# A change to a kernel

A Trainium2 kernel in raw Bass. Each change is traced through the code before it is run; then its result is given, and at the end why.

## The inputs

From the reference program:

~~~python
D_MODEL = 1024
BATCH = 1
SEQ = 256
DEPTH = 4
N_MIXERS = 3
EPS = 1e-6
SB_HEAD_DIM = 64
SB_HEADS = D_MODEL // SB_HEAD_DIM
Q_BLOCK = 128
CHUNK = 128
SG_WIDTH = D_MODEL
SG_GROUPS = 8
SG_HEAD_DIM = SG_WIDTH // SG_GROUPS
SSM_GROUP = 16
SSM_GROUPS = D_MODEL // SSM_GROUP
SSM_STATE = 64
DT_MIN = 1e-3
DT_MAX = 1e-1
D_FF = 2816
CONV_K = 3
N_A = (DEPTH + 2) // 3
N_B = (DEPTH + 1) // 3
N_C = DEPTH // 3
DEPTH_2 = 1
GRID_W = 64
CTX_LEN = 256
ROPE_THETA = 10000.0
V_HEAD_DIM = 128
QK_NOPE_DIM = 128
QK_ROPE_DIM = 64
Q_LORA_RANK = 256
KV_LORA_RANK = 256
MLA_HEADS = D_MODEL // (2 * V_HEAD_DIM)
MLA_WIDTH = MLA_HEADS * V_HEAD_DIM
QK_HEAD_DIM = QK_NOPE_DIM + QK_ROPE_DIM
HGRN_KEY_DIM = 128
HGRN_VAL_DIM = 128
HGRN_HEADS = D_MODEL // (2 * HGRN_VAL_DIM)
HGRN_WIDTH = HGRN_HEADS * HGRN_KEY_DIM
CHUNK_2 = 64
MIX_WIDTH = MLA_WIDTH + HGRN_HEADS * HGRN_VAL_DIM
IN_COLS = sum(IN_SIZES)
D_FF_2 = -(-8 * D_MODEL // (3 * 256)) * 256
_drawn_inputs = setup_inputs
def setup_inputs(seed=0):
    out = dict(first_inputs(seed))
    for name, value in second_inputs(seed + 1).items():
        if name != "x":
            out[name + "_2"] = value
    return out
def setup_inputs(seed=0):
    import zlib
    import numpy as np
    out = dict(_drawn_inputs(seed))
    spreads = {}
    factors = {'sg_norm_g': 2.915,
     'ssm_lam_re': 8.0,
     'ssm_log_dt': 2.725,
     'ssm_b_re': 3.581,
     'ssm_b_im': 3.573,
     'ssm_c_re': 3.613,
     'ssm_c_im': 3.474,
     'ffn_conv_b': 4.426,
     'ctx_2': 4.007,
     'g_norm_mix_2': 3.686,
     'g_norm_ffn_2': 3.736,
     'g_q_norm_2': 8.0,
     'w_uq_2': 2.977,
     'g_kv_norm_2': 8.0,
     'lb_fwd_2': 7.446,
     'lb_bwd_2': 8.0,
     'g_hgrn_norm_2': 8.0}
    for name, (base, spread) in spreads.items():
        noise = np.random.default_rng([zlib.crc32(name.encode()), seed]).standard_normal(out[name].shape)
        drawn = base * np.exp(spread * noise) if base else spread * noise
        out[name] = __import__('jax').numpy.asarray(drawn.astype(out[name].dtype))
    for name, factor in factors.items():
        out[name] = (out[name] * factor).astype(out[name].dtype)
    return out
~~~

## The kernel

This version passes the check below. Parts that the changes do not touch are left out, as marked.

~~~python
from contextlib import ExitStack
import numpy as np
import concourse.bass as bass
from concourse import mybir
F32 = mybir.dt.float32
R32 = mybir.dt.float32r
BF16 = mybir.dt.bfloat16
ALU = mybir.AluOpType
ACT = mybir.ActivationFunctionType
AX = mybir.AxisListType
P = 128
T = 256
D = 1024
KT = D // P
EPS = 1e-6
UNIT = 2048
RING = 3
FF = 2816
FT = FF // P
HEADS = 16
PLAN = [("qkv", 12), ("wo", 4), ("ffn", 33), ("sg", 8), ("wo", 4), ("ffn", 33), ("ssm", 4),
        ("mod", 8), ("glu", 8), ("ffn", 33), ("qkv", 12), ("wo", 4), ("ffn", 33),
        ("in2", 14), ("wo", 4), ("ffn", 33)]
STARTS = [sum(n for _, n in PLAN[:i]) for i in range(len(PLAN) + 1)]
# ... lines 25 to 31 stand in the diff
    for m, n in MODS:
        if s >= m:
            s += n
# ... lines 35 to 40 stand in the diff
    first, second, whole = slice(0, CH // 2), slice(CH // 2, CH), slice(0, CH)
    return ((first, whole), (second, second)) if d == 0 else ((first, first), (second, whole))
def vector_columns():
    at, n = {}, 0
    for name, k in (("norm_g", 4 * 2 * KT), ("final_norm_g", KT), ("sg_norm_g", KT), ("ssm_d", KT),
                    ("conv", 4 * 2 * FT * 4), ("b_mod", 6 * KT), ("g_mix", KT), ("g_ffn", KT),
                    ("g_q", 2), ("g_kv", 2), ("lb_fwd", 8), ("lb_bwd", 8), ("g_on", 1),
                    ("g_final", KT), ("c", 2 * KT), ("eps", 1),
# ... lines 49 to 54 left out
CI, CNU, CNO, CON, CMK, CTR, CRT, CTB, CRO = 0, 128, 256, 384, 512, 640, 768, 832, 896
NCST = 960
QHEADS = 4
NOPE, ROPE = 128, 64
# ... lines 59 to 62 left out
class Tally:
    def __init__(self):
# ... lines 65 to 67 left out
        self.norm = 0
        self.op = 0
        self.up = 0
# ... lines 71 to 73 left out
        self.xn = 0
        self.normed = 0
        self.wide = 0
        self.free = 0
def program(nc, wst, mst, crow, vec, cst, xin, sgw, sgb, sbc, ctxin, ropes, out):
    with ExitStack() as ctx:
# ... lines 80 to 85 left out
        wlo = sb("wlo", [P, RING, UNIT], R32)
        XH = sb("XH", [P, KT, 2 * T], R32)
        XL = sb("XL", [P, KT, 2 * T], R32)
        HH = sb("HH", [P, 2, T], R32)
        HL = sb("HL", [P, 2, T], R32)
        XT = sb("XT", [P, KT, T])
        AR = sb("AR", [P, 20480])
        VEC = sb("VEC", [P, NVEC])
        CST = sb("CST", [P, NCST])
# ... lines 95 to 97 left out
        MODV = sb("MODV", [P, 6 * KT, 2])
        MODG = sb("MODG", [P, 2, KT, 2])
        SM = sb("SM", [P, 512])
        PS = ctx.enter_context(nc.psum_tensor("PS", [P, 8, 512], F32))
        def ar(off, *shape):
            n = int(np.prod(shape))
            v = AR[:, off:off + n]
# ... lines 105 to 109 left out
        ident, negU, negones, ones = (CST[:, o:o + P] for o in (CI, CNU, CNO, CON))
        tril = CST[:, CTR:CTR + P]
        rt = CST[:, CRT:CRT + 64]
        def vcol(name, i):
            return VEC[:, VC[name] + i:VC[name] + i + 1]
# ... lines 115 to 120 stand in the diff
        SQ = ar(2048, KT, T)
        CA = ar(4096, 2, 2, T)
        SG = ar(5120, 2, T)
        HID = ar(5632, 2, T)
        RMS = SM[:, 0:T]
        RSTD = SM[:, T:2 * T]
        RSTX = AR[:, 1280:1536]
        B0 = 6144
        XN = ar(B0, KT, T)
        RMSC, RCOL = SM[:, 248:250], SM[:, 250:252]
        QK = ar(B0, 2 * KT, T)
        V = ar(B0 + 4096, 2, D)
# ... lines 133 to 137 left out
        GV = ar(B0, 2, D)
# ... lines 139 to 142 left out
        GJ = ar(B0 + 8192, 2, D)
# ... lines 144 to 181 left out
        CT = ar(8192, KT, T)
# ... lines 183 to 189 left out
        RT = [AR[0:64, MW + 2560:MW + 3584], AR[0:64, 4096:5120]]
        CB = [ar(o, 4, T) for o in (16384, 2048)]
        CA1 = [ar(o, 4, T) for o in (17408, 8192)]
        W1, W2, W3 = AR[:, 3072:4096], AR[:, 4096:5120], AR[:, 18432:19456]
        M64 = VEC[:, VC["conv"]:VC["conv"] + 512]
# ... lines 195 to 200 left out
        MX, NMX, PSM, PRS = (SM[:, 8 * i:8 * i + 8] for i in range(4))
        LBD = SM[:, 32:48].rearrange("p (d h r) -> p d h r", d=2, h=4)
        LBM, LBS, LBV, OML = (SM[:, 48 + 8 * i:56 + 8 * i].rearrange("p (d h) -> p d h", d=2) for i in range(4))
        EL = [SM[:, 80 + 16 * d:96 + 16 * d].rearrange("p (h c) -> p h c", c=4) for d in range(2)]
        names = ["const_in", "vec_in", "x_in", "sg_in", "s5_in", "w_hi", "w_lo", "w_used", "pp_taken",
                 "sq_ready", "norm_sum", "rms_ready", "rstd_ready", "xn_ready", "op_hi", "op_lo", "conv0",
                 "conv1", "silu_ready", "hid_ready", "hh_ready", "hl_ready", "x_in2", "gain_in", "square", "square_sum", "col_sum", "rmsc_ready",
                 "rcol_ready", "diag_ready", "row_sum", "rstd_row", "conv2", "gu_ready", "y_out", "acc_taken", "acc_ready", "setup",
                 "zc_ready", "ex_ready", "ln_ready", "sp_ready", "wb_ready", "sc_ready", "c_ready", "o_ready",
                 "gss_ready", "grms_ready", "grstd_ready", "gvn_ready", "mix_ready", "gs_ready", "gtril",
                 "gy_ready", "glu_sig", "glu_mul", "link", "s5_step", "s5_dt", "s5_den", "s5_bt", "s5_set", "s5_c2", "s5_k0",
# ... lines 212 to 218 stand in the diff
                 "d1_ready", "e1_ready", "e2_ready", "qk_ready", "kwt", "kwt_out", "s0_sum", "s_ready",
                 "at_sum", "kd_sum", "at_out", "kd_out", "su_sum", "h_out", "h_sq", "h_sum", "h_rms", "h_y"]
        S = {n: sem(n) for n in names}
        w_loaded = [sem(f"w_loaded{i}") for i in range(RING)]
        block = ctx.enter_context(nc.Block())
        @block.sync
        def _(sp):
# ... lines 226 to 245 left out
            def loads(u0, u1):
                n = (u1 - u0) // RING if not any(u0 <= u + RING < u1 for u in RAW_USED) else 0
                if n > 1:
                    with sp.Fori(0, n) as it:
# ... lines 250 to 254 left out
            def late(n):
                if n < 2:
                    if n == 0:
                        sp.wait_ge(S["col_sum"], 1)
                elif n == 8:
                    sp.wait_ge(S["acc_taken"], 12)
                    sp.wait_ge(S["col_sum"], 7)
                elif n > 9 or n < 8:
                    sp.wait_ge(S["ml_used"], n - 1)
# ... lines 264 to 269 stand in the diff
                + [ATT1 + 7, ATT1 + 15, IN0 + RING, UNITS + 1]
            for a, b in zip(cuts, cuts[1:]):
                if a in (ATT0 + 7, ATT1 + 7):
# ... lines 273 to 281 left out
        def _(act):
            t = Tally()
            def split_hi(s, it=None):
                u, r = unit_of(s), s % RING
                step = 0 if it is None else it
                act.wait_ge(w_loaded[u % RING], 16 * (u // RING + 1) + 16 * step)
                if s >= RING:
                    act.wait_ge(S["w_used"], unit_of(s - RING) + 1 + RING * step)
                act.activation(whi[:, r, :], raw[:, u % RING, :], ACT.Copy).then_inc(S["w_hi"], 1)
            def ahead(u):
                while t.s < limit(u) and t.s <= split_index(u) + 2:
                    split_hi(t.s)
# ... lines 294 to 296 left out
            def squares(ready, src=XT):
                for mp in range(4):
                    ready(mp)
                    act.activation(SQ[:, 2 * mp:2 * mp + 2, :], src[:, 2 * mp:2 * mp + 2, :], ACT.Square)\
                        .then_inc(S["sq_ready"], 1)
            def rms():
                act.wait_ge(S["norm_sum"], t.norm + 1)
# ... lines 304 to 309 stand in the diff
                    act.wait_ge(S["xn_ready"], t.xn + 1)
                    t.xn += 1
                    if shift is None:
                        act.activation(XH[:, k, at:at + T], XN[:, k, :], ACT.Copy).then_inc(S["op_hi"], 1)
                    else:
                        sh = MODV[:, shift[0] + k, shift[1]:shift[1] + 1]
                        act.activation(XH[:, k, at:at + T], XN[:, k, :], ACT.Identity, bias=sh)\
                            .then_inc(S["op_hi"], 1)
                t.op += KT
            def fresh(i, ready):
                for mp in range(4):
                    ready(mp)
                    for k in (2 * mp, 2 * mp + 1):
                        act.activation(XH[:, k, 0:T], XT[:, k, :], ACT.Identity, scale=vcol("norm_g", i * KT + k))\
                            .then_inc(S["op_hi"], 1)
# ... lines 325 to 327 left out
            def scales():
                ahead(t.u)
                act.wait_ge(S["col_sum"], t.free + 1)
# ... lines 331 to 336 stand in the diff
                    act.wait_ge(S["normed"], t.normed + 2 * mp + 2)
                squares(ready)
                t.normed += KT
            def residual(i=None):
# ... lines 341 to 347 left out
                if i is None:
                    squares(ready)
                else:
                    fresh(i, ready)
            def ffn(layer, conv=True, aside=None, tail=None, then=None):
                u0, q0, up0, hid0 = t.u, t.pp, t.up, t.hid
                def up(j, it=None):
                    k = 0 if it is None else it
                    u = u0 + 2 + 3 * (j // 2 - 1) + j % 2 if j >= 2 else u0 + j
                    if conv:
                        act.wait_ge(S["pp_taken"], q0 + j + 1 + 2 * k)
                        for i in range(2):
                            c = VC["conv"] + (layer * FT + j) * 8 + 4 * i
                            w2 = VEC[:, c + 2:c + 3] if it is None else VEC[:, bass.ds(it * 16 + c + 2, 1)]
                            cb = VEC[:, c + 3:c + 4] if it is None else VEC[:, bass.ds(it * 16 + c + 3, 1)]
                            a = act.activation(CA[:, j % 2, i, :], UA[:, j % 2, i, :], ACT.Identity, bias=cb, scale=w2)
                        a.then_inc(S["conv0"], 1)
                        act.wait_ge(S["conv2"], up0 + j + 1 + 2 * k)
                        act.activation(SG[:, j % 2, :], CA[:, j % 2, 1, :], ACT.Silu).then_inc(S["silu_ready"], 1)
                    else:
                        act.wait_ge(S["w_used"], u + 1 + 3 * k)
                        act.activation(SG[:, j % 2, :], PS[:, 4 + (q0 + j) % 2, T:2 * T], ACT.Silu)\
                            .then_inc(S["silu_ready"], 1)
                def hidden(h, it=None):
                    k = 0 if it is None else it
                    act.wait_ge(S["hid_ready"] if conv else S["pp_taken"], (up0 if conv else q0) + 2 * h + 2 + 2 * k)
                    if h > 0:
                        act.wait_ge(S["w_used"], u0 + 2 + 3 * h + 3 * k)
                    act.activation(HH[:, :, :], HID, ACT.Copy).then_inc(S["hh_ready"], 1)
                if conv:
                    scales()
                act.preload_act_table(ACT.Silu)
                for j in range(2):
# ... lines 381 to 396 stand in the diff
                    up(2 * n + j)
                hidden(n)
                split_hi(s1 + 2)
# ... lines 400 to 407 left out
                if then is None:
                    squares(ready)
                else:
                    fresh(then, ready)
                t.u += 1
                t.pp += FT
                t.up += FT
                t.hid += FT // 2
            def silu_row(n):
                act.wait_ge(S["c_in"], 16 * n)
                act.activation(CROW, CROW, ACT.Silu).then_inc(S["c_row"], 1)
            def attention(i):
# ... lines 420 to 426 left out
                act.wait_ge(S["rcol_ready"], t.free)
# ... lines 428 to 438 left out
                n0 = t.att
                for p in range(10):
                    if p < 8:
                        act.wait_ge(S["zc_ready"], n0 + p + 1)
                        act.activation(EX[:, p % 2, :], ZC[:, p % 2, :], ACT.Exp).then_inc(S["ex_ready"], 1)
                        act.wait_ge(S["ex_ready"], n0 + p + 1)
                        act.activation(LN[:, p % 2, :], EX[:, p % 2, :], ACT.Ln, bias=1.0)\
                            .then_inc(S["ln_ready"], 1)
                    if 1 <= p < 9:
                        r = (p - 1) % 3
                        act.wait_ge(S["c_ready"], n0 + p)
                        act.activation(WB[:, (p - 1) % 2, :].rearrange("p (a b) -> p a b", a=2),
                                       PS[:, 2 * r:2 * r + 2, 0:384], ACT.Exp).then_inc(S["wb_ready"], 1)
                    if p >= 2:
                        act.wait_ge(S["o_ready"], n0 + p - 1)
                        act.activation(XH[:, p - 2, T:2 * T], PS[:, 6 + p % 2, 0:T], ACT.Copy)\
                            .then_inc(S["op_hi"], 1)
# ... lines 456 to 458 left out
            def gating(i):
                scales()
                act.wait_ge(S["rcol_ready"], t.free)
# ... lines 462 to 480 left out
                for n in range(4):
                    act.wait_ge(S["gy_ready"], n + 1)
                    act.activation(XH[:, 2 * n:2 * n + 2, T:2 * T], GU[:, 2 * n:2 * n + 2, :], ACT.Copy)\
                        .then_inc(S["op_hi"], 1)
# ... lines 485 to 492 left out
            def sines():
                for i, tab in enumerate((TS, TC)):
                    act.wait_ge(S["s5_angle"], i + 1)
                    act.activation(tab, tab, ACT.Sin, scale=-6.283185).then_inc(S["s5_table"], 1)
                act.activation(SIN1, PH, ACT.Sin, scale=6.283185).then_inc(S["s5_table"], 1)
                act.activation(COS1, COS1, ACT.Sin, scale=-6.283185).then_inc(S["s5_table"], 1)
# ... lines 499 to 505 left out
            def state_space(i):
# ... lines 507 to 519 left out
                for b in range(4):
# ... lines 521 to 524 left out
                    act.activation(XH[:, 2 * b:2 * b + 2, T:2 * T], y, ACT.Copy).then_inc(S["op_hi"], 1)
# ... lines 526 to 539 left out
            def last_mixer():
# ... lines 541 to 585 left out
                def decays(d, part):
                    b, mid = CB[d], GL[d][:, 1]
                    if part == 0:
                        act.wait_ge(S["d1_ready"], d + 1)
                        act.activation(KA[d], mid, ACT.Exp, scale=-1.0).then_inc(S["e1_ready"], 1)
# ... lines 591 to 597 left out
                    if part == 2:
                        act.activation(GL[d][:, 0], GL[d][:, 0], ACT.Exp, scale=-1.0).then_inc(S["e2_ready"], 1)
# ... lines 600 to 622 left out
                scale = float(NOPE + ROPE) ** -0.5
                act.activation(QN, PS[:, 0:2, :].rearrange("p a (b c) -> p (a b) c", b=2), ACT.Copy, scale=scale)\
                    .then_inc(S["q_out"], 1)
                act.activation(QR[0:64], PS[0:64, 2:4, :].rearrange("p a (b c) -> p (a b) c", b=2), ACT.Copy,
                               scale=scale).then_inc(S["q_out"], 1)
# ... lines 628 to 670 left out
                a.then_inc(S["op_hi"], 1)
# ... lines 672 to 676 left out
                for b in range(2):
                    act.wait_ge(S["h_sum"], b + 1)
                    act.activation(W3[:, 512 * b:512 * b + 512], PS[:, 2 + b, :], ACT.Sqrt, bias=vcol("eps", 0),
                                   scale=1.0 / P).then_inc(S["h_rms"], 1)
                for b in range(2):
                    act.wait_ge(S["h_y"], 3 + b)
                    act.activation(XH[:, 4 + 2 * b:6 + 2 * b, 0:T],
                                   W1[:, 512 * b:512 * b + 512].rearrange("p (h t) -> p h t", h=2), ACT.Copy)\
                        .then_inc(S["op_hi"], 1)
                t.op += 3
                residual()
            def landed(mp):
# ... lines 689 to 691 left out
                if mp == 2:
                    split_hi(0)
# ... lines 694 to 696 left out
            act.dma_start(CROW, crow).then_inc(S["c_in"], 16)
# ... lines 698 to 700 left out
            ffn(0, then=2)
# ... lines 702 to 705 left out
            ffn(1, then=4)
            state_space(5)
            ffn(2, then=6)
            act.dma_start(CROW, crow).then_inc(S["c_in"], 16)
# ... lines 710 to 720 stand in the diff
            norm((3 * KT, 0))
            ffn(0, conv=False)
            rms()
        @block.vector
        def _(dve):
            t = Tally()
            def split_lo(s, it=None):
                u, r = unit_of(s), s % RING
                step = 0 if it is None else it
                dve.wait_ge(S["w_hi"], s + 1 + RING * step)
                dve.tensor_tensor(wlo[:, r, :], raw[:, u % RING, :], whi[:, r, :].bitcast(F32), ALU.subtract)\
                    .then_inc(S["w_lo"], 1)
            def ahead(u):
                while t.s < limit(u) and t.s <= split_index(u) + 2:
                    split_lo(t.s)
# ... lines 736 to 738 left out
            def low(dst, src, hi, n):
                dve.wait_ge(S["op_hi"], n)
                dve.tensor_tensor(dst, src, hi.bitcast(F32), ALU.subtract).then_inc(S["op_lo"], 1)
            def rstd():
                dve.wait_ge(S["rms_ready"], t.norm + 1)
                dve.reciprocal(RSTX, RMS).then_inc(S["rstd_ready"], 1)
                dve.wait_ge(S["rstd_ready"], t.norm + 1)
                t.norm += 1
            def norm(g, src=XT, shift=None, at=0):
                rstd()
                for k in range(KT + 1):
                    if k < KT:
                        dve.scalar_tensor_tensor(XN[:, k, :], src[:, k, :], g(k), RSTX,
                                                 ALU.mult, ALU.mult).then_inc(S["xn_ready"], 1)
                    if k >= 1:
                        m = k - 1
                        if shift is None:
                            low(XL[:, m, at:at + T], XN[:, m, :], XH[:, m, at:at + T], t.op + k)
                        else:
                            dve.wait_ge(S["op_hi"], t.op + k)
                            sh = MODV[:, shift[0] + m, shift[1]:shift[1] + 1]
                            dve.scalar_tensor_tensor(XL[:, m, at:at + T], XN[:, m, :], sh,
                                                     XH[:, m, at:at + T].bitcast(F32), ALU.add, ALU.subtract)\
                                .then_inc(S["op_lo"], 1)
                t.op += KT
            def fresh_low(i, k):
                dve.wait_ge(S["op_hi"], t.op + k + 1)
                dve.scalar_tensor_tensor(XL[:, k, 0:T], XT[:, k, :], vcol("norm_g", i * KT + k),
                                         XH[:, k, 0:T].bitcast(F32), ALU.mult, ALU.subtract).then_inc(S["op_lo"], 1)
            def scales():
                ahead(t.u)
                dve.wait_ge(S["rmsc_ready"], t.free + 1)
                dve.reciprocal(RCOL, RMSC).then_inc(S["rcol_ready"], 1)
                dve.wait_ge(S["rcol_ready"], t.free + 1)
# ... lines 773 to 782 stand in the diff
                                         RSTD.unsqueeze(1).broadcast_to([P, 2, T]), ALU.mult, ALU.mult)\
                    .then_inc(S["pp_taken"], 1)
                t.u += 1
                t.pp += 1
            def norm_stream(name):
                rstd()
                for k in range(KT):
                    dve.scalar_tensor_tensor(XT[:, k, :], XT[:, k, :], vcol(name, k), RSTX, ALU.mult, ALU.mult)\
# ... lines 791 to 794 left out
            def modulated(n, bank):
                dve.wait_ge(S["mod_sum"], n + 1)
                dve.tensor_tensor(MODV[:, 16 * n:16 * n + 16, :].rearrange("p (q c) r -> p q c r", c=4),
# ... lines 798 to 801 left out
            def modulated_gain(i):
                r = 1 if i else 2
                sc = MODV[:, (3 * i + 1) * KT:(3 * i + 2) * KT, 0:r]
                name = ("g_mix", "g_ffn")[i]
# ... lines 806 to 813 stand in the diff
                    w = ML[n % 2][:, j * D:(j + 1) * D]
# ... lines 815 to 825 stand in the diff
                ahead(t.u - 1)
                for mp in range(4):
                    used(t.u)
# ... lines 829 to 837 left out
            def ffn(layer, conv=True, aside=None, then=None):
                u0, q0, up0, hid0 = t.u, t.pp, t.up, t.hid
                def take(j, it=None):
                    k = 0 if it is None else it
                    u = u0 + 2 + 3 * (j // 2 - 1) + j % 2 if j >= 2 else u0 + j
                    bank = PS[:, 4 + (q0 + j) % 2, :].rearrange("p (a b) -> p a b", a=2)
                    dve.wait_ge(S["w_used"], u + 1 + 3 * k)
                    dve.tensor_tensor(UA[:, j % 2], bank, RSTD.unsqueeze(1).broadcast_to([P, 2, T]), ALU.mult)\
                        .then_inc(S["pp_taken"], 1)
                def up(j, it=None):
                    k = 0 if it is None else it
                    bank = PS[:, 4 + (q0 + j) % 2, :].rearrange("p (a b) -> p a b", a=2)
                    if conv:
                        dve.wait_ge(S["conv0"], up0 + j + 1 + 2 * k)
                        for back in (1, 2):
                            for i in range(2):
                                c = VC["conv"] + (layer * FT + j) * 8 + 4 * i + 2 - back
                                w = VEC[:, c:c + 1] if it is None else VEC[:, bass.ds(it * 16 + c, 1)]
                                y = CA[:, j % 2, i, back:T]
                                ins = dve.scalar_tensor_tensor(y, UA[:, j % 2, i, 0:T - back], w, y, ALU.mult, ALU.add)
                            if back == 1:
                                ins.then_inc(S["conv1"], 1)
                                dve.wait_ge(S["conv1"], up0 + j + 1 + 2 * k)
                            else:
                                ins.then_inc(S["conv2"], 1)
                        dve.wait_ge(S["silu_ready"], up0 + j + 1 + 2 * k)
                        dve.tensor_tensor(HID[:, j % 2, :], CA[:, j % 2, 0, :], SG[:, j % 2, :], ALU.mult)\
                            .then_inc(S["hid_ready"], 1)
                    else:
                        if j >= 2 and j % 2 == 0:
                            dve.wait_ge(S["hl_ready"], hid0 + j // 2 + k)
                        dve.wait_ge(S["silu_ready"], up0 + j + 1 + 2 * k)
                        dve.tensor_tensor(HID[:, j % 2, :], bank[:, 0, :], SG[:, j % 2, :], ALU.mult)\
                            .then_inc(S["pp_taken"], 1)
                def hidden(h, it=None):
                    k = 0 if it is None else it
                    dve.wait_ge(S["hh_ready"], hid0 + h + 1 + k)
                    dve.tensor_tensor(HL[:, :, :], HID, HH[:, :, :].bitcast(F32), ALU.subtract)\
                        .then_inc(S["hl_ready"], 1)
                if conv:
                    scales()
                for j in range(2):
                    if conv:
                        take(j)
# ... lines 882 to 899 stand in the diff
                        take(2 * n + j)
                    split_lo(s1 + j)
                    up(2 * n + j)
                hidden(n)
                split_lo(s1 + 2)
# ... lines 905 to 907 left out
                for mp in range(4):
# ... lines 909 to 912 left out
                    if conv:
                        x = XT[:, 2 * mp:2 * mp + 2, :]
                        ins = dve.tensor_tensor(x, PS[:, mp, :].rearrange("p (a b) -> p a b", a=2), x, ALU.add)
                    else:
                        for m in (2 * mp, 2 * mp + 1):
                            ins = dve.scalar_tensor_tensor(XT[:, m, :], PS[:, mp, (m % 2) * T:(m % 2 + 1) * T],
                                                           MODV[:, 5 * KT + m, 0:1], XT[:, m, :],
                                                           ALU.mult, ALU.add)
                    ins.then_inc(S["acc_taken"], 1)
                    if then is not None:
                        for k in (2 * mp, 2 * mp + 1):
                            fresh_low(then, k)
                if then is not None:
# ... lines 926 to 930 left out
                t.up += FT
                t.hid += FT // 2
            def attention(i):
                scales()
                late = 0 if i == 1 else 8
# ... lines 936 to 941 stand in the diff
                    ahead(t.u)
                    late_rows(late + 4 + n)
                    t.u += 1
                    t.pp += 1
                if late:
                    late_sums()
                n0 = t.att
                for p in range(10):
                    r = p % 3
                    if p < 8:
                        dve.wait_ge(S["sc_ready"], n0 + p + 1)
# ... lines 953 to 955 left out
                        dve.wait_ge(S["ln_ready"], n0 + p + 1)
# ... lines 957 to 959 left out
                    if p >= 2:
                        low(XL[:, p - 2, T:2 * T], PS[:, 6 + p % 2, 0:T], XH[:, p - 2, T:2 * T], t.op + p - 1)
# ... lines 962 to 990 left out
            def gating(i):
# ... lines 992 to 1001 left out
                for c in range(2):
                    dve.tensor_tensor_reduce(GJ[:, c, :], GV[:, c, :], GV[:, c, :], 1.0, 0.0, ALU.mult, ALU.add,
                                             SM[:, c:c + 1]).then_inc(S["gss_ready"], 1)
                dve.wait_ge(S["grms_ready"], 1)
                dve.reciprocal(SM[:, 4:6], SM[:, 2:4]).then_inc(S["grstd_ready"], 1)
# ... lines 1007 to 1036 left out
            def link(ins):
                links[0] += 1
                ins.then_inc(S["link"], 1)
                dve.wait_ge(S["link"], links[0])
            def state_space(i):
# ... lines 1042 to 1058 left out
                def products(s):
# ... lines 1060 to 1072 left out
                    dve.tensor_tensor(wk[2], wk[2], wk[3], ALU.subtract).then_inc(S["v_ready"], 1)
                    dve.wait_ge(S["v_ready"], s + 1)
                def scans(s):
# ... lines 1076 to 1097 left out
                    if c == 0:
                        dve.wait_ge(S["jump_parts"], qd + 1)
                        dve.tensor_tensor(JRE[:, c8], JA[:, c8], JB[:, c8], ALU.subtract).then_inc(S["jump"], 1)
# ... lines 1101 to 1142 left out
            def last_mixer():
# ... lines 1144 to 1146 left out
                dve.tensor_tensor(LBD[:, :, :, 1], raw_lb[:, :, :, 1], LBM, ALU.subtract).then_inc(S["lb_d"], 1)
# ... lines 1148 to 1155 left out
                for i, (c, r, g) in enumerate(((CKV, RC, "g_kv"), (CQ, RQ, "g_q"))):
# ... lines 1157 to 1159 left out
                    dve.reciprocal(r, r).then_inc(S["crinv"], 1)
# ... lines 1161 to 1185 left out
                def context_sums(d, part):
# ... lines 1187 to 1199 left out
                    if part == 1:
                        dve.tensor_tensor(RS[d], RS[d], GL[d][:, 1], ALU.subtract).then_inc(S["scan_r"], 1)
# ... lines 1202 to 1329 left out
                dve.wait_ge(S["op_hi"], t.op + 1)
                for k in range(4):
                    ins = dve.tensor_tensor(XL[:, k, 0:T], QN[:, k, :], XH[:, k, 0:T].bitcast(F32), ALU.subtract)
                ins.then_inc(S["op_lo"], 1)
# ... lines 1334 to 1352 left out
                for mp in range(4):
                    ahead(t.u)
                    used(t.u)
                    for m in (2 * mp, 2 * mp + 1):
                        b = PS[:, 4 + t.pp % 2, (m % 2) * T:(m % 2 + 1) * T]
                        ins = dve.scalar_tensor_tensor(XT[:, m, :], b, MODV[:, 2 * KT + m, 0:1], XT[:, m, :],
# ... lines 1359 to 1364 left out
            dve.tensor_copy(IDB[:, :], ident).then_inc(S["setup"], 1)
            dve.tensor_copy(MKB[:, :], CST[:, CMK:CMK + P]).then_inc(S["setup"], 1)
            dve.wait_ge(S["gain_in"], 16)
            for k in range(KT):
                if k == 4:
                    split_lo(0)
# ... lines 1371 to 1378 left out
            dve.reciprocal(DEN, DEN).then_inc(S["s5_den"], 1)
            attention(1)
            ffn(0, then=2)
            gating(3)
            ffn(1, then=4)
# ... lines 1384 to 1393 stand in the diff
            norm(mod_gain(1, 0), XT, (3 * KT, 0))
            ffn(0, conv=False)
            norm_stream("g_final")
        @block.tensor
        def _(pe):
# ... lines 1399 to 1406 left out
            def x(k, a=0, b=T):
                return XH[:, k, a:b], XL[:, k, a:b]
# ... lines 1409 to 1416 left out
            def modulation_turned(n, bank):
                pe.wait_ge(S["mod_rows"], n + 1)
                rows = ident.rearrange("p (q r) -> p q r", r=32)[:, :, 0:2]
# ... lines 1420 to 1428 left out
            def operand(first, k, per=1):
                if first and k % per == 0:
                    pe.wait_ge(S["op_lo"], t.op + k // per + 1)
# ... lines 1432 to 1456 left out
            def scale_sums(unit, m, k):
                if (unit, m, k) == (0, 1, 3):
                    pe.wait_ge(S["square_sum"], t.free + 1)
                    for c in range(2):
                        for i in range(2):
                            mm = pe.matmul(PS[:, 6, c:c + 1], SQ[:, i, c * P:(c + 1) * P], ones[:, 0:1],
                                           start=(i == 0), stop=(i == 1))
                    mm.then_inc(S["col_sum"], 1)
                if (unit, m, k) == (1, 0, 3):
                    pe.wait_ge(S["diag_ready"], t.free + 1)
                    for c in range(2):
                        mm = pe.matmul(PS[:, 6, T + c * P:T + (c + 1) * P], ones, DG[:, c * P:(c + 1) * P],
# ... lines 1469 to 1474 stand in the diff
                    mm = pe.matmul(PS[:, 6, 0:T], ones, SQ[:, k, :], start=(k == 0), stop=(k == KT - 1))
                if mp == 3:
                    mm.then_inc(S["norm_sum"], 1)
                    t.norm += 1
# ... lines 1479 to 1482 left out
            def ffn(aside=None, free=True, then=True):
                u0, q0, hid0 = t.u, t.pp, t.hid
                def up(j, it=None):
                    k = 0 if it is None else it
                    u = u0 + 2 + 3 * (j // 2 - 1) + j % 2 if j >= 2 else u0 + j
                    if q0 + j >= 2:
                        pe.wait_ge(S["pp_taken"], q0 + j - 1 + 2 * k)
                    pe.wait_ge(S["w_lo"], split_index(u) + 1 + 3 * k)
                    slot = split_index(u) % RING
                    for m in range(2):
                        for kt in range(KT):
                            operand(it is None and j == 0 and m == 0, kt)
                            mm = product(PS[:, 4 + (q0 + j) % 2, m * T:(m + 1) * T],
                                         w(slot, kt * 256 + m * P, kt * 256 + m * P + P),
                                         x(kt), kt == 0, kt == KT - 1)
                            if free and it is None:
                                scale_sums(j, m, kt)
                    mm.then_inc(S["w_used"], 1)
# ... lines 1501 to 1538 left out
            def attention():
# ... lines 1540 to 1545 left out
                n0 = t.att
                kw = dict(skip_group_check=True)
                for p in range(10):
                    if p < 8:
                        r = p % 3
                        if p >= 3:
                            pe.wait_ge(S["wb_ready"], n0 + p - 2)
# ... lines 1553 to 1563 left out
                    if 1 <= p < 9:
                        r = (p - 1) % 3
                        pe.wait_ge(S["sp_ready"], n0 + p)
# ... lines 1567 to 1573 left out
                    if p >= 2:
                        h = p - 2
                        pe.wait_ge(S["wb_ready"], n0 + h + 1)
                        if h >= 2:
                            pe.wait_ge(S["op_lo"], t.op + h - 1)
# ... lines 1579 to 1605 left out
            def last_mixer():
# ... lines 1607 to 1613 left out
                def unit(kind, first=False):
# ... lines 1615 to 1800 left out
                pe.wait_ge(S["op_lo"], t.op + 1)
                for part in range(2):
                    for n in range(2):
# ... lines 1804 to 1807 left out
                        for k in range(4 * part, 4 * part + 4):
                            if part and n == 0 and k % 2 == 0:
                                pe.wait_ge(S["op_lo"], t.op + k // 2)
# ... lines 1811 to 1844 left out
            def state_space():
# ... lines 1846 to 1869 left out
                def outputs(s):
# ... lines 1871 to 1886 left out
                    for kk in range(2):
                        for i, (cm, cn, x5) in enumerate(((CRE, C2RE, 0), (CRE, C2RE, 2), (CIM, C2IM, 1), (CIM, C2IM, 3))):
# ... lines 1889 to 1912 left out
            ffn()
            gating()
            ffn()
# ... lines 1916 to 1926 stand in the diff
            ffn(free=False, then=False)
        @block.gpsimd
        def _(pool):
            links = [0]
            def link(ins):
                links[0] += 1
                ins.then_inc(S["s5_step"], 1)
                pool.wait_ge(S["s5_step"], links[0])
# ... lines 1935 to 2040 left out
            for s in range(8):
                (c, qd), wk = step5(s), W5[s % 2]
                tc, ts = (AR[:, B0 + o + 512 * qd:B0 + o + 512 * qd + 512] for o in (12288, 10240))
# ... lines 2044 to 2048 left out
def unit_pairs(w, pairs=None):
    k, n = w.shape
    return w.reshape(k // P, P, n // 256, 256).transpose(2, 1, 0, 3).reshape(n // 256, P, -1)
def unit_ffn(w_a, w_g, w_down):
    both = np.stack([w_a.reshape(D, FT, P), w_g.reshape(D, FT, P)], axis=2).reshape(D, FT * 2 * P)
    up, down = unit_pairs(both), w_down.reshape(FT // 2, 2, P, D).transpose(0, 2, 1, 3).reshape(FT // 2, P, -1)
    order = [up[0:2]]
    for h in range(1, FT // 2):
        order += [up[2 * h:2 * h + 2], down[h - 1:h]]
    return np.concatenate(order + [down[-1:]])
def fm(v):
    return v.reshape(-1, P).T
def kernel(**inputs):
    import numpy as _np
# ... lines 2063 to 2065 left out
    a = {k: _np.asarray(v) for k, v in inputs.items()}
    ffn = [unit_ffn(a["ffn_w_up"][i][:, :FF], a["ffn_w_up"][i][:, FF:], a["ffn_w_down"][i]) for i in range(4)]
    glu = _np.stack([a["ssm_w_glu"][0][:, :D].reshape(D, KT, P), a["ssm_w_glu"][0][:, D:].reshape(D, KT, P)],
                    axis=2).reshape(D, 2 * D)
    sg = a["sg_w_in"][0]
# ... lines 2071 to 2076 stand in the diff
              unit_pairs(a["sb_w_qkv"][1]), unit_pairs(a["sb_w_o"][1]), ffn[3]]
    win, wuq, wukv = a["w_in_2"][0], a["w_uq_2"][0], a["w_ukv_2"][0]
    col = lambda i, n: unit_pairs(win[:, i:i + n])
    rows = lambda w: w.reshape(-1, P, w.shape[1]).transpose(1, 0, 2).reshape(P, -1)
    uq = wuq.reshape(256, 4, 192)
    uq = _np.concatenate([uq[:, :, :NOPE].reshape(256, -1), uq[:, :, NOPE:].reshape(256, -1)], axis=1)
    ukv = wukv.reshape(256, 4, 2, P).transpose(0, 2, 1, 3).reshape(256, D)
    stream += [col(256, 256), col(0, 256), col(2112, 512), col(2624, 512),
               _np.concatenate([rows(win[:, 512:576]), rows(uq)], axis=1)[None], rows(ukv)[None],
               col(576, 512), col(1600, 512), col(1088, 512),
               unit_pairs(a["w_out_2"][0]), unit_ffn(a["w_up_2"][0], a["w_gate_2"][0], a["w_down_2"][0])]
    stream.append(_np.zeros((1, P, UNIT), _np.float32))
    stream = _np.concatenate(stream)
    cw, cb = a["ffn_conv_w"], a["ffn_conv_b"]
    taps = _np.concatenate([cw, cb[:, None]], axis=1).reshape(4, 4, 2, FT, P)
    taps = taps.transpose(4, 0, 3, 2, 1).reshape(P, -1)
    lb = lambda v: v.reshape(2, 4, P).transpose(2, 1, 0).reshape(P, 8)
    pairs = lambda v: v.reshape(32, P).T
    vec = _np.concatenate([
        fm(a["norm_g"].reshape(-1)), fm(a["final_norm_g"]), fm(a["sg_norm_g"][0]), fm(a["ssm_d"][0]), taps,
# ... lines 2097 to 2099 left out
        _np.stack([fm(a["c_2"][0]), fm(a["c_ctx_2"])], axis=2).reshape(P, 2 * KT),
        _np.full((P, 1), EPS, _np.float32),
        pairs(a["ssm_lam_re"][0].reshape(-1)), pairs(a["ssm_lam_im"][0].reshape(-1)),
        pairs(_np.repeat(a["ssm_log_dt"][0], 64))], axis=1)
# ... lines 2104 to 2139 left out
~~~

## The check

Each version is built for the chip and then run in the instruction-level simulator with its race detector on. The run must end, and the outputs must be finite and agree with the reference within bounds. A version can fail by a data race, a semaphore race, a deadlock, NaN or inf, wrong values, a read of memory that it has not written, or a refusal by the build. The simulator fills memory that was never written with NaN and refuses most reads of bytes that still belong to an earlier tile.

## Change 1, to the kernel above

~~~diff
--- before.py
+++ after.py
@@ -25,7 +25,7 @@
 UNITS = STARTS[-1]
 MODS = (STARTS[7], 8),
 ATT0, ATT1 = STARTS[0], STARTS[10]
-LATE = tuple(range(8, 16)) + tuple(range(8))
+LATE = tuple(range(8, 16)) + (16,) + tuple(range(8))
 def split_index(u):
     return u - sum(min(max(u - m, 0), n) for m, n in MODS)
 def unit_of(s):
@@ -35,6 +35,8 @@
     return s
 def is_mod(u):
     return any(m <= u < m + n for m, n in MODS)
+def parts(n, cut):
+    return [(i, min(i + 2, n)) for i in range(0, n, 2)] if cut else [(0, n)]
 def step5(s):
     return s % 2, s // 2
 def quarters(d):
@@ -115,6 +117,7 @@
         SCP = SM[:, 256:512].rearrange("p (k s) -> p k s", s=32)
         MROW = AR[:, 2048:2560]
         CROW = AR[:, 0:D]
+        CSS, CRMS, CINV = (AR[:, 1840 + 2 * i:1842 + 2 * i] for i in range(3))
         ML = AR[:, 2048:4096], AR[:, 4096:6144]
         UA = ar(0, 2, 2, T)
         DG = AR[:, 1024:1280]
@@ -212,7 +215,7 @@
                  "s5_angle", "s5_table", "s5_xb", "s5_turned", "s5_b", "bu_ready", "bu_mult",
                  "v_ready", "scan_ready", "rot_ready", "x5_ready", "jump", "jump_parts", "y5_ready", "y5_sum",
                  "gelu5", "silu_c", "scp_nil", "mod_rows", "mod_sum", "mod_vec", "ctx_in", "mod_gain",
-                 "c_in", "c_row", "ml_in0", "ml_in1", "ml_used",
+                 "c_in", "c_row", "ctx_sq", "ctx_rms", "ctx_inv", "ctx_diag", "ctx_row", "ml_in0", "ml_in1", "ml_used",
                  "normed", "wide_taken", "csq", "csum", "crms", "crinv", "cnormed", "kv_part", "q_out", "rot",
                  "roped", "mla_s", "mla_mx", "mla_p", "mla_pn", "mla_t", "mla_pt", "mla_o", "mla_om", "lb_d",
                  "lb_e", "hg_ready", "sig_ready", "f_ready", "lf_ready", "scan_r", "exp_r", "kw_ready",
@@ -264,6 +267,9 @@
                 sp.dma_start(ML[n % 2], mst[LATE[n]]).then_inc(S[f"ml_in{n % 2}"], 16)
             def loads_late(u0, n0):
                 for k in range(8):
+                    if k == 0 and n0:
+                        late(n0)
+                        n0 += 1
                     load(u0 + k, 0)
                     late(n0 + k)
             cuts = [RING, ATT0 + 7, ATT0 + 15] + sorted([m + RING for m, _ in MODS] + [m + n + RING for m, n in MODS])\
@@ -304,6 +310,14 @@
                 act.activation(RMS, PS[:, 6, 0:T], ACT.Sqrt, bias=vcol("eps", 0), scale=1.0 / D)\
                     .then_inc(S["rms_ready"], 1)
                 t.norm += 1
+            def context_high(p):
+                if p > 3:
+                    return
+                for k in (2 * p, 2 * p + 1):
+                    act.wait_ge(S["xn_ready"], t.xn + 1)
+                    t.xn += 1
+                    act.activation(XH[:, k, T:2 * T], XN[:, k, :], ACT.Identity, bias=MODV[:, k, 1:2])\
+                        .then_inc(S["op_hi"], 1)
             def norm(shift=None, at=0):
                 rms()
                 for k in range(KT):
@@ -331,6 +345,9 @@
                 act.activation(RMSC, PS[:, 6, 0:2], ACT.Sqrt, bias=vcol("eps", 0), scale=1.0 / D)\
                     .then_inc(S["rmsc_ready"], 1)
                 t.free += 1
+                if t.free == 8:
+                    act.wait_ge(S["ctx_sq"], 2)
+                    act.activation(CRMS, CSS, ACT.Sqrt, bias=vcol("eps", 0), scale=1.0 / D).then_inc(S["ctx_rms"], 1)
             def norm_stream():
                 rms()
                 def ready(mp):
@@ -381,16 +398,17 @@
                     ahead(u0 + j)
                     up(j)
                 hidden(0)
-                if aside:
-                    aside()
                 n = FT // 2 - 1
                 s1 = t.s
-                with act.Fori(0, n - 1) as it:
-                    for j in range(2):
-                        split_hi(s1 + j, it)
-                        up(2 + j, it)
-                    split_hi(s1 + 2, it)
-                    hidden(1, it)
+                for p, (b, e) in enumerate(parts(n - 1, aside)):
+                    if aside:
+                        aside(p)
+                    with act.Fori(0, e - b) as it:
+                        for j in range(2):
+                            split_hi(s1 + 3 * b + j, it)
+                            up(2 + 2 * b + j, it)
+                        split_hi(s1 + 3 * b + 2, it)
+                        hidden(1 + b, it)
                 s1 += 3 * (n - 1)
                 for j in range(2):
                     split_hi(s1 + j)
@@ -710,11 +728,8 @@
             attention(7)
             act.dma_start(CT, ctxin).then_inc(S["ctx_in"], 16)
             act.dma_start(RP[0:64], ropes).then_inc(S["ctx_in"], 16)
-            def context():
-                act.wait_ge(S["ctx_in"], 32)
-                squares(lambda mp: None, CT)
-                norm((0, 1), T)
-            ffn(3, aside=context)
+            ffn(3, aside=context_high)
+            t.op += KT
             norm_stream()
             norm((0, 0))
             last_mixer()
@@ -773,10 +788,18 @@
                 for c in range(2):
                     ins = dve.tensor_scalar(DG[:, c * P:(c + 1) * P], ident, RCOL[:, c:c + 1], None, ALU.mult)
                 ins.then_inc(S["diag_ready"], 1)
+                if t.free == 7:
+                    dve.wait_ge(S["ctx_rms"], 1)
+                    dve.reciprocal(CINV, CRMS).then_inc(S["ctx_inv"], 1)
                 dve.wait_ge(S["row_sum"], t.free + 1)
                 dve.tensor_copy(RSTD, PS[:, 6, T:2 * T]).then_inc(S["rstd_row"], 1)
                 dve.wait_ge(S["rstd_row"], t.free + 1)
                 t.free += 1
+                if t.free == 8:
+                    dve.wait_ge(S["ctx_inv"], 1)
+                    for c in range(2):
+                        ins = dve.tensor_scalar(DG[:, c * P:(c + 1) * P], ident, CINV[:, c:c + 1], None, ALU.mult)
+                    ins.then_inc(S["ctx_diag"], 1)
             def scaled(dst, scale=1.0):
                 used(t.u)
                 dve.scalar_tensor_tensor(dst, PS[:, 4 + t.pp % 2, :].rearrange("p (a b) -> p a b", a=2), scale,
@@ -806,8 +829,8 @@
                 g = VEC[:, VC[name]:VC[name] + KT].unsqueeze(2).broadcast_to([P, KT, r])
                 dve.scalar_tensor_tensor(MODG[:, i, :, 0:r], sc, 1.0, g, ALU.add, ALU.mult).then_inc(S["mod_gain"], 1)
             def late_rows(n):
-                if n % 8 == 0:
-                    dve.wait_ge(S["c_row"], n // 8 + 1)
+                if n in (0, 9):
+                    dve.wait_ge(S["c_row"], n // 9 + 1)
                 dve.wait_ge(S[f"ml_in{n % 2}"], 16 * (n // 2 + 1))
                 for j in range(2):
                     q = 16 + 2 * LATE[n] + j
@@ -815,11 +838,30 @@
                     ins = dve.tensor_tensor_reduce(w, w, CROW, 1.0, 0.0, ALU.mult, ALU.add, MODV[:, q, 0:1])
                 ins.then_inc(S["ml_used"], 1)
             def late_sums():
-                dve.wait_ge(S["ml_used"], 16)
+                dve.wait_ge(S["ml_used"], 17)
                 v = MODV[:, 16:48, 0]
                 dve.tensor_tensor(v, v, VEC[:, VC["b_mod"] + 16:VC["b_mod"] + 48], ALU.add).then_inc(S["mod_vec"], 1)
                 dve.wait_ge(S["mod_vec"], 2)
                 modulated_gain(1)
+            def context_squares(n):
+                dve.wait_ge(S[f"ml_in{n % 2}"], 16 * (n // 2 + 1))
+                for c in range(2):
+                    w = ML[n % 2][:, c * D:(c + 1) * D]
+                    dve.tensor_tensor_reduce(w, w, w, 1.0, 0.0, ALU.mult, ALU.add, CSS[:, c:c + 1]).then_inc(S["ctx_sq"], 1)
+                dve.wait_ge(S["ctx_sq"], 2)
+                dve.memset(SM[:, 504:505], 0.0).then_inc(S["ml_used"], 1)
+            def context_operand(p):
+                if p == 0:
+                    dve.wait_ge(S["ctx_in"], 32)
+                    dve.wait_ge(S["ctx_row"], 1)
+                    link(dve.tensor_copy(RSTX, PS[:, 6, 0:T]))
+                for k in (2 * p, 2 * p + 1) if p < 4 else ():
+                    dve.scalar_tensor_tensor(XN[:, k, :], CT[:, k, :], MODG[:, 0, k, 1:2], RSTX, ALU.mult, ALU.mult)\
+                        .then_inc(S["xn_ready"], 1)
+                for k in (2 * p - 2, 2 * p - 1) if p else ():
+                    dve.wait_ge(S["op_hi"], t.op + k + 1)
+                    dve.scalar_tensor_tensor(XL[:, k, T:2 * T], XN[:, k, :], MODV[:, k, 1:2],
+                                             XH[:, k, T:2 * T].bitcast(F32), ALU.add, ALU.subtract).then_inc(S["op_lo"], 1)
             def mod_gain(i, s):
                 return lambda k: MODG[:, i, k, s:s + 1]
             def residual(i):
@@ -882,18 +924,19 @@
                     ahead(u0 + j)
                     up(j)
                 hidden(0)
-                if aside:
-                    aside()
                 n = FT // 2 - 1
                 s1 = t.s
-                with dve.Fori(0, n - 1) as it:
-                    for j in range(2):
-                        if conv:
-                            take(2 + j, it)
-                        split_lo(s1 + j, it)
-                        up(2 + j, it)
-                    split_lo(s1 + 2, it)
-                    hidden(1, it)
+                for p, (b, e) in enumerate(parts(n - 1, aside)):
+                    if aside:
+                        aside(p)
+                    with dve.Fori(0, e - b) as it:
+                        for j in range(2):
+                            if conv:
+                                take(2 + 2 * b + j, it)
+                            split_lo(s1 + 3 * b + j, it)
+                            up(2 + 2 * b + j, it)
+                        split_lo(s1 + 3 * b + 2, it)
+                        hidden(1 + b, it)
                 s1 += 3 * (n - 1)
                 for j in range(2):
                     if conv:
@@ -936,6 +979,9 @@
                 for n in range(8):
                     ahead(t.u)
                     scaled(QK[:, 2 * n:2 * n + 2, :], 0.125 if n < 4 else 1.0)
+                    if n == 3 and late:
+                        context_squares(late)
+                        late += 1
                     if n >= 4:
                         late_rows(late + n - 4)
                 for n in range(4):
@@ -1384,10 +1430,8 @@
             state_space(5)
             ffn(2, then=6)
             attention(7)
-            def context():
-                dve.wait_ge(S["ctx_in"], 32)
-                norm(mod_gain(0, 1), CT, (0, 1), T)
-            ffn(3, aside=context)
+            ffn(3, aside=context_operand)
+            t.op += KT
             norm_stream("final_norm_g")
             norm(mod_gain(0, 0), XT, (0, 0))
             last_mixer()
@@ -1469,6 +1513,11 @@
                                        start=True, stop=True)
                     mm.then_inc(S["row_sum"], 1)
                     t.free += 1
+                if (unit, m, k, t.free) == (1, 1, 5, 8):
+                    pe.wait_ge(S["ctx_diag"], 1)
+                    for c in range(2):
+                        mm = pe.matmul(PS[:, 6, c * P:(c + 1) * P], ones, DG[:, c * P:(c + 1) * P], start=True, stop=True)
+                    mm.then_inc(S["ctx_row"], 1)
             def sums(mp):
                 pe.wait_ge(S["sq_ready"], 4 * t.norm + mp + 1)
                 for k in (2 * mp, 2 * mp + 1):
@@ -1916,11 +1965,8 @@
             state_space()
             ffn()
             attention()
-            def context():
-                for mp in range(4):
-                    sums(mp)
-                t.op += KT
-            ffn(context, then=False)
+            t.op += KT
+            ffn(then=False)
             for mp in range(4):
                 sums(mp)
             last_mixer()
@@ -2071,6 +2117,7 @@
     wm = a["w_mod_2"][0]
     mod, wm = unit_pairs(wm[:, :2 * D]), wm[:, 2 * D:]
     late = wm.T.reshape(16, 2, P, D).transpose(0, 2, 1, 3).reshape(16, P, UNIT)
+    late = _np.concatenate([late, a["ctx_2"][0].reshape(2, P, D).transpose(1, 0, 2).reshape(1, P, UNIT)])
     stream = [unit_pairs(a["sb_w_qkv"][0]), unit_pairs(a["sb_w_o"][0]), ffn[0],
               unit_pairs(sg[:, D:]), unit_pairs(sg[:, :D]), unit_pairs(a["sg_w_o"][0]), ffn[1],
               unit_pairs(a["ssm_w_in"][0]), mod, unit_pairs(glu), ffn[2],
~~~

### Trace

1. Hunks in order.
- `LATE` gains entry 16 at position 8, so there are 17 late loads.
- `parts` cuts a loop range in twos.
- `CSS, CRMS, CINV` sit at AR 1840..1845.
- Six names are added: `ctx_sq`, `ctx_rms`, `ctx_inv`, `ctx_diag`, `ctx_row` (five new) beside the existing `c_row`.
- `loads_late` issues `late(8)` before the first unit.
- ACT: `context_high`, `CRMS` in `scales`, split loop in `ffn`, whole-pass `context` removed.
- DVE: `CINV` and a second `DG` in `scales`; `late_rows`/`late_sums` counts; `context_squares`, `context_operand`; split loop; a call at `n == 3` of attention.
- PE: ones times `DG` into PS bank 6, columns 0:256; `context` sums removed.
- Host: `late` gains a 17th block, the context rows.

2. Does the late stream still count? With n0=8: k=0 gives `late(8)`, then `late(9)`; k=1 `late(10)`; k=7 `late(16)`. Slot 0 takes 8, 10, .. 16. `context_squares(8)` waits `ml_in0` at 16*5=80, and slot 0 has had loads 0,2,4,6,8, so 80 is exact. `late_rows(9)` waits `ml_in1` 80 after loads 1,3,5,7,9. `late(10)` waits `ml_used` 9, which is the increment of `context_squares`. `late` becomes 9 at n=3, so rows 9..12 run at n=4..7 and 13..16 at the next four units; total 17, as `late_sums` waits. `c_row`: n=0 waits 1, n=9 waits 2. Counts agree.

3. Can SP block? `late(9+k)` waits `ml_used` 8+k, met at QK unit k+2, while the next load is for unit k+8. The DVE is far from needing that unit. `late(8)` waits `acc_taken` 12 and `col_sum` 7, and the latter falls in attention unit 0, loaded earlier. No cycle appears.

4. Split loop: n=10, so `parts(9, aside)` is (0,2),(2,4),(4,6),(6,8),(8,9). Middle part b=4: `up(10+j)`, `split_hi(s1+12+j)`, `hidden(5)`; with it=1, u advances by 3, which fits three units per trip. Last part b=8, one trip: `up(18)`, `up(19)`, `hidden(9)`; the tail then takes up 20, 21. Without `aside` the range is (0,9) as before. p runs 0..4, `context_high` returns at 4, and DVE at p=4 does only XL 6 and 7.

5. Does the context exchange deadlock? DVE p=0 writes XN 0,1 and increments `xn_ready`; ACT p=0 waits those two, writes XH and increments `op_hi`; DVE p=1 writes XN 2,3, then waits `op_hi` t.op+1, t.op+2. Each wait is met by an earlier aside. `t.op += KT` follows on ACT, DVE and PE, so counts meet. `RSTX` is copied through `link`, which waits. XN (6144..8191) and CT (8192..10239) are disjoint.

6. Bank 6: `ctx_diag` follows DVE's `rstd_row` wait, so the RSTD copy out of bank 6 has ended before PE writes columns 0:256. DG is rewritten after `row_sum` 8, when PE has read it. `CINV` waits `ctx_rms`, and the later read of it waits `ctx_inv`. `CSS` is written before ACT's `ctx_sq` 2. Whether unprinted buffers reach AR 1840 is in lines left out.

7. `context_squares` ends with `dve.memset(SM[:, 504:505], 0.0).then_inc(S["ml_used"], 1)`. Is column 504 scratch? `RSTD = SM[:, T:2 * T]` with T=256 is SM 256..511, so column 504 is RSTD column 248. RSTD was filled in `scales()` at the head of attention(7), by `dve.tensor_copy(RSTD, PS[:, 6, T:2 * T])`. It is live: `scaled` reads `RSTD.unsqueeze(1).broadcast_to(...)` for all QK units 0..7, and the memset falls after unit 3. Units 4..7 (the K half) therefore read it afterwards.

8. Is the memset ordered with the read in `scaled` at n=4? It increments `ml_used`; DVE waits that name only in `late_sums`, after all twelve units. Indirect routes: SP sees `ml_used` 9 before `late(10)`, and DVE waits that load at n=5, after `scaled` of n=4. `scaled` at n=4 waits `w_used` of unit 4; PE's unit 4 needs split 4 and the take of unit 2, both before the memset. The split of index 6 in `ahead` at n=4 waits `w_hi`, which rests on the use of unit 3. No route carries the memset's completion to the n=4 read.

9. Does the DVE queue itself order it? The Trainium skill's VectorE page says the pipeline drain does not make a same-engine read-after-write safe, and asks for a semaphore. One intervening op is reported to hide it on silicon, but that is no ordering by semaphore. The kernel's neighbours wait on their own increments for exactly this, for instance `rstd_row`, `conv1` and `ctx_inv`. So the write to SM 504 and the read of SM 256..511 are an unordered pair.

10. If the order came out by luck, token 248's K column would be multiplied by 0 in every head of attention(7): finite but altered weights for the queries that see that key. That would be wrong values as a second, later fault, found only at the comparison.

11. The remaining host hunk: `ctx_2[0].reshape(2,P,D).transpose(1,0,2)` puts token c*128+p on partition p at columns c*D, as `context_squares` reads; the DG diagonal then spreads rstd of token c*128+p to column c*128+p. Consistent.

12. Weighing: counts, loops and bank 6 close. The memset into live RSTD does not. The unordered memset and `scaled` read exist on every schedule and meet the race detector in attention(7), ahead of the value comparison. The forecast is a data race on SM column 504, with wrong values as the alternative.

Verdict before the run: it fails with a data race (chance of passing: 5 in 100).

### Result

The version failed with a data race.

~~~text
RaceCondition: Single-core race (core 0)
READ(SM) without proper synchronization with prior op WRITE(SM) which is DVE instruction #962, but this READ is only synchronized with DVE instructions through #961.
Prior Instruction I-3457 : DVE Memset wait:S[ctx_sq]>=2 out=[dt.float32@SM_set+504:[[512, 128], [1, 1]]] mode=Const constant=0  update:S[ml_used]++1
Current Instruction I-3461 : DVE TensorScalarPtr wait:S[w_used]>=152 out=[dt.float32@AR_set+8192:[[20480, 128], [1, 512]]] in=[dt.float32@PS_set+2048:[[4096, 128], [1, 512]], 1, dt.float32@SM_set+256:[[512, 128], [0, 2], [1, 256]]] op0=AluOpType.mult reverse0=False op1=AluOpType.mult reverse1=False apply_transpose=False is_tensor_scalar_addr=False is_scalar_tensor_tensor=True is_tensor_tensor_scan=False negate_second_output=False  update:S[pp_taken]++1
~~~

## Trying a fix

Step 7 found this race: Memset #962 writes SM+504, inside RSTD, and `scaled` reads SM+256..511 knowing DVE only through #961. The ML slot, owned until `ml_used`, needs no scratch column. A related count slip: PE adds `t.op += KT` before `ffn(then=False)`, so `operand` awaits context halves.

~~~diff
--- before.py
+++ after.py
@@ -850,5 +850,5 @@
                     dve.tensor_tensor_reduce(w, w, w, 1.0, 0.0, ALU.mult, ALU.add, CSS[:, c:c + 1]).then_inc(S["ctx_sq"], 1)
                 dve.wait_ge(S["ctx_sq"], 2)
-                dve.memset(SM[:, 504:505], 0.0).then_inc(S["ml_used"], 1)
+                dve.memset(ML[n % 2][:, 0:1], 0.0).then_inc(S["ml_used"], 1)
             def context_operand(p):
                 if p == 0:
@@ -1966,6 +1966,6 @@
             ffn()
             attention()
+            ffn(then=False)
             t.op += KT
-            ffn(then=False)
             for mp in range(4):
                 sums(mp)
~~~

The memset now hits a column both reductions have left, by `ctx_sq` 2, and the next load into that slot waits for `ml_used` 9, so RSTD stays whole. With the PE count moved, unit 0 of `ffn(3)` waits only for its own operand, which should remove a hidden deadlock. Left-out lines could still use AR 1840..1845 or `t.op` in another way; that is the main risk. Chance of passing: 69 in 100.

The patched version passed the check.

The run confirms both edits together; neither was tested alone, and the patched version was not run on a chip. The memset now writes a slot that the next load may not overwrite before `ml_used` 9, so RSTD stays intact: a cure that keeps the change's work. Moving the PE count restores the operand waits of `ffn(3)`. That the old placement would hang was not run. AR 1840..1845 caused no failure here, which answers the forecast's worry about left-out lines.

## Why change 1 failed

The rule comes from the message, and the Trainium skill's VectorE page agrees: queue order and the pipeline drain do not make a same-engine read-after-write safe; the reader needs a wait or an explicit drain that the writer's completion must precede. Before the change these lines needed no such wait in mid-attention: RSTD was written by the copy in `scales()`, which DVE follows with its wait on `rstd_row`, and nothing else printed wrote to it before the QK units had read it.

A chip would be harmed too, since by the code a zero lands in live RSTD and scales token 248 in later K units (not run).

The second fault has its own rule: a counter that forms wait targets may be raised only after the waits that still need its old value. With `t.op` raised first, the first product of `ffn(3)` asks for `op_lo` counts that DVE issues only after `hidden(0)`, which itself needs that product: likely a deadlock (not run). Before the change, PE raised it in the `context` callback, most likely called after the first two units, as on ACT and DVE; that line is left out.

The trace in hindsight. The forecast was right. Steps 7 to 9 decided it, and the message names that pair.

Step 5 is false: "`t.op += KT` follows on ACT, DVE and PE, so counts meet"; on PE it precedes `ffn(then=False)`, which likely deadlocks (not run). Step 12's "counts, loops and bank 6 close" inherits this.

Step 3: "`late(9+k)` waits `ml_used` 8+k" fails at k=0, because `n > 9 or n < 8` excludes 9 and `late(9)` waits for nothing. Step 1: "Six names are added"; five are.

Step 10's zeroed K column follows from the code but was not run; the patched version lacks it. Its "found only at the comparison" overlooks the likely hang in `ffn(3)`. Step 6 left AR 1840 to omitted lines; the patched version keeps those buffers and passes.

To carry over. When a change adds a dummy write just to carry a semaphore increment, check which named views cover that column and whether any is still to be read. When a counter bump moves out of a callback, check on each engine whether it now precedes waits that use the counter.
